# A change to a kernel

A Trainium2 kernel in raw Bass. Each change is traced through the code before it is run; then its result is given, and at the end why.

## The inputs

From the reference program:

~~~python
D_MODEL = 1024
BATCH = 1
SEQ = 256
DEPTH = 2
N_META = 16
EPS = 1e-6
GATE_CLAMP = 1.0 - 1e-6
CONV_DIM = D_MODEL // 2
CONV_K = 31
MLA_HEADS = D_MODEL // 128
Q_RANK = D_MODEL // 4
KV_RANK = D_MODEL // 8
NOPE_DIM = 64
ROPE_DIM = 32
V_DIM = 64
QK_DIM = NOPE_DIM + ROPE_DIM
ROPE_BASE = 10000.0
Q_BLOCK = 128
HGRN_HEADS = D_MODEL // 256
HGRN_DK = 128
HGRN_DV = (D_MODEL // 2) // HGRN_HEADS
HGRN_CHUNK = 64
D_FF = 4 * D_MODEL
N_BRANCH = 3
SPLIT_SIZES = (
    2 * CONV_DIM,
    Q_RANK,
    KV_RANK,
    ROPE_DIM,
    HGRN_HEADS * HGRN_DK,
    HGRN_HEADS * HGRN_DK,
    HGRN_HEADS * HGRN_DV,
    HGRN_HEADS * HGRN_DV,
    N_BRANCH * D_MODEL,
)
SPLIT_POINTS = tuple(int(s) for s in np.cumsum(SPLIT_SIZES)[:-1])
N_IN = int(sum(SPLIT_SIZES))
DEEPNORM_ALPHA = (2.0 * DEPTH) ** 0.25
DEEPNORM_BETA = (8.0 * DEPTH) ** -0.25
LN_EPS = 1e-5
N_ATTN_HEADS = 8
REL_BUCKETS = 32
REL_MAX_DIST = 2048
A_HEADS = 8
A_HEAD_DIM = D_MODEL // 16
A_BLOCK = 128
def setup_inputs(seed=0):
    out = dict(first_inputs(seed))
    for name, value in second_inputs(seed + 1).items():
        if name != "x":
            out[name + "_2"] = value
    return out
def setup_inputs(seed=0):
    import zlib
    import numpy as np
    out = dict(_drawn_inputs(seed))
    spreads = {}
    factors = {'conv_ln_b': 4.386,
     'q_a_norm_g': 3.512,
     'q_norm_g': 3.492,
     'k_norm_g': 3.84,
     'rel_bias_2': 4.632,
     'ab_conv_2': 2.825,
     'ab_head_norm_2': 34.105,
     'c_gate_b_2': 8.0,
     'c_cmp_pos_2': 4.663,
     'moe_br_g_2': 7.07,
     'moe_br_e_2': 26.068}
    for name, (base, spread) in spreads.items():
        noise = np.random.default_rng([zlib.crc32(name.encode()), seed]).standard_normal(out[name].shape)
        drawn = base * np.exp(spread * noise) if base else spread * noise
        out[name] = jnp.asarray(drawn.astype(out[name].dtype))
    for name, factor in factors.items():
        out[name] = (out[name] * factor).astype(out[name].dtype)
    return out
~~~

## The kernel

This version passes the check below. Parts that the changes do not touch are left out, as marked.

~~~python
from contextlib import ExitStack
import numpy as np
import concourse.bass as bass
from concourse import mybir
F32 = mybir.dt.float32
F32R = mybir.dt.float32r
I32 = mybir.dt.int32
ALU = mybir.AluOpType
ACT = mybir.ActivationFunctionType
AX = mybir.AxisListType
D = 1024
KT = D // 128
# ... lines 13 to 32 left out
NEXP, EH = 16, D // 2
GROUP = NEXP // 4
EXPERT_CHUNKS = 12
GROUP_ROWS = GROUP * EXPERT_CHUNKS * 128
NEG = -1e30
A_SCALE, C_SCALE = 64 ** -0.5, 128 ** -0.5
CHUNK = 1024
RING = 4
ROUTED_RING = 6
SPLIT = 4
# ... lines 43 to 57 left out
def weight_stream(i):
# ... lines 59 to 61 left out
        at = np.cumsum([0, 1024, 256, 128, 32, 512, 512, 512, 512, 3072])
        conv, cq, ckv, rope, hq, hf, hi, hg, gate = (w[:, at[j] : at[j + 1]] for j in range(9))
# ... lines 64 to 82 left out
    part = lambda j: w[:, 512 * j : 512 * j + 512]
    out += [feature_chunks(part(0)), feature_chunks(part(1)), token_chunks(part(2))]
    out += [feature_chunks(part(3)), feature_chunks(part(4)), token_chunks(part(5)), feature_chunks(part(6))]
    out += [feature_chunks(i["ab_w_out_2"][0])]
    moe = lambda l: experts(i["moe_w_gate_2"][l], i["moe_w_up_2"][l], i["moe_w_down_2"][l])
    out += [moe(0)]
# ... lines 89 to 96 left out
    out += [padded(w2), feature_chunks(i["c_w_out_2"][0]), moe(1)]
# ... lines 98 to 104 left out
    at, out = 0, {}
# ... lines 106 to 116 left out
CONSTS, NCONST = layout([
    ("ident", 128), ("flip", 128), ("ones", 128), ("causal", 528), ("logcount", 256), ("tri", SB),
    ("cos", T), ("sin", T), ("bucket", 384), ("rank", 4), ("pick", 31), ("eps", 2)])
# ... lines 120 to 122 left out
        at, n = PARAMS[name]
# ... lines 124 to 149 left out
        at = PARAMS[f"rbias{l}"][0]
# ... lines 151 to 161 left out
def constants():
    out = np.zeros((128, NCONST), np.float32)
    def put(name, a, row=0):
        at, n = CONSTS[name]
# ... lines 166 to 184 left out
    put("pick", np.tile(np.eye(31)[15], (128, 1)))
    put("eps", np.tile([EPS, LN_EPS], (128, 1)))
    put("rank", np.tile([4.0, 3.0, 2.0, 1.0], (128, 1)))
    return out
class Lane:
    def __init__(self, eng, step):
        self.eng, self.step, self.count = eng, step, {}
    def __call__(self, ins, sem=None):
        sem = sem or self.step
        n = self.count[sem.name] = self.count.get(sem.name, 0) + 1
        ins.then_inc(sem, 1)
        self.eng.wait_ge(sem, n)
class Splits:
    def __init__(self):
# ... lines 199 to 204 stand in the diff
        if routed:
            m = len(self.routed) % ROUTED_RING
            slot = m if m >= RING else (len(self.slot) - len(self.routed) + m) % RING
            self.routed[n] = routed
        before = self.last.get(slot)
        self.slot.append(slot)
        self.before.append(before)
        self.turn.append(1 if before is None else self.turn[before] + 1)
        self.last[slot] = n
    def limit(self, mark):
        begun, n = self.marks[mark]
        count = min(begun - 1 + SPLIT, len(self.chunks))
        while count and self.chunks[count - 1] > n - 2 + RING and self.before[self.chunks[count - 1]] not in self.known:
            count -= 1
        return count
class Follower:
    def __init__(self, splits, split):
        self.splits, self.split, self.next, self.paused = splits, split, 0, False
        self.ceilings = [splits.first["moe", l, "gate", 0, 0] for l in range(2)] + [len(splits.chunks)]
    def __call__(self, mark):
        while not self.paused and self.next < min(self.splits.limit(mark), self.ceilings[0]):
            self.one()
    def one(self):
        self.split(self.next, self.splits.chunks[self.next])
        self.next += 1
    def to(self, n):
        while self.next < n:
            self.one()
class Banks:
# ... lines 234 to 254 left out
    def freed(self, key):
        return self.free[self.of[key][0]]
    def await_read(self, eng, key):
        b, n = self.of[key]
        eng.wait_ge(self.free[b], n + 1)
def build_program(nc, stream, params, consts, x_in, out, scratch):
    n_chunks = stream.shape[0] // 128
    with ExitStack() as ctx:
# ... lines 263 to 265 left out
        def sem(name):
            if name not in sems:
                sems[name] = ctx.enter_context(nc.semaphore(name))
            return sems[name]
        ring = sb("ring", RING, CHUNK)
        W_HI = sb("W_HI", SPLIT, CHUNK, dtype=F32R)
        W_LO = sb("W_LO", SPLIT, CHUNK, dtype=F32R)
# ... lines 273 to 283 left out
        size = 212000 // 4 - ((RING + 2 * SPLIT) * CHUNK + 5 * KT * T + 8 * TP + NPAR + NCONST + 16 * 256 + 2 * TP + 264 + 120 + 64)
# ... lines 285 to 292 left out
        with ExitStack() as parts:
# ... lines 294 to 298 left out
            for l in range(DEPTH):
                width = T - first_column(l)
                row = -(-width // 64) * 64
                with ExitStack() as phase:
                    for tile, name, n in ((F1_HI, "F1_HI", FH), (F1_LO, "F1_LO", FH), (FN_HI, "FN_HI", KT), (FN_LO, "FN_LO", KT)):
                        tile.append(sb(f"{name}{l}", n, row, dtype=F32R, stack=phase)[:, :, :width])
                    F1.append(sb(f"F1{l}", 4, width, stack=phase))
                    assert 2 * (KT + FH) * row + 4 * width <= size
            with ExitStack() as phase:
# ... lines 308 to 316 left out
                SLOTG = sb("SLOTG", 3 * GROUP, stack=phase)
# ... lines 318 to 381 left out
        VC = at_region(2, 128)
        CG = at_region(2, 24)
        BLK = [b.rearrange("p (i n) -> p i n", i=32) for b in (at_region(960), MIX[:, :, :].rearrange("p k t -> p (k t)")[:, :960])]
        CHID = BC
        def par(name, rows=128):
            at, n = PARAMS[name]
            return PAR[:rows, at : at + n]
        def cst(name, lo=0, n=None, rows=128):
            at, w = CONSTS[name]
            return CST[:rows, at + lo : at + lo + (w if n is None else n)]
        def ones(k, m):
            return cst("ones", 0, m, k)
        ident = lambda k: cst("ident", 0, k, k)
        HT = XT[:, :, N_META:T]
# ... lines 396 to 402 stand in the diff
            return ring[:, s, :] if s < RING else SQ[:, CHUNK * (s - RING) : CHUNK * (s - RING) + CHUNK]
        block = ctx.enter_context(nc.Block())
        SCHEDULE = schedule()
        @block.tensor
        def _(pe):
            state = {"n": 0, "held": None, "release": []}
            keys = {}
            def filled(done):
                splits.marks[keys.pop(done.name)] = (len(splits.chunks), state["n"])
            def mm(dst, w, x, start=True, stop=True, done=None):
                if isinstance(w, tuple):
                    mm(dst, w[0], x[0], start, False)
                    mm(dst, w[0], x[1], False, False)
                    mm(dst, w[1], x[0], False, stop, done)
                    return
                ins = nc.tensor.matmul(dst, w, x, start=start, stop=stop, skip_group_check=True)
                if done is not None:
                    ins.then_inc(done, 1)
                    filled(done)
                elif state["release"]:
                    ins.then_inc(state["release"].pop(0), 1)
            def turn(dst, src, k, done=None):
                ins = nc.tensor.transpose(dst, src, ident(k))
                if done is not None:
                    ins.then_inc(done, 1)
# ... lines 428 to 434 stand in the diff
                state["release"] += [state["held"]] if state["held"] is not None else []
                state["held"] = split_used if split else w_used
# ... lines 437 to 443 stand in the diff
            def take(*key, bank=None):
                dst = banks.take(pe, key, bank)
                keys[banks.filled(key).name] = key
                return dst, banks.filled(key)
            def project(key, x, n=T, chunks=1, ready=None):
                dst, done = take(*key)
                for c in range(chunks):
                    w = chunk(isinstance(x(0), tuple))
                    for k in range(KT):
                        last = c == chunks - 1 and k == KT - 1
                        if ready is not None:
                            ready(8 * c + k)
                        mm(dst[:, :n], columns(w, 128 * k, 128), x(8 * c + k), c + k == 0, last, done if last else None)
            def tokens(key, x, tiles):
                dsts = [take(*key, i) for i in range(len(tiles))]
                for c in range(4):
                    w = chunk(isinstance(x(0, 0, 128), tuple))
                    splits.marks[(*key, "chunks")] = (len(splits.chunks), state["n"])
                    for i, (lo, n) in enumerate(tiles):
                        for k in range(2):
                            last = c == 3 and k == 1
                            mm(dsts[i][0][:n, :], x(2 * c + k, lo, n), columns(w, 512 * k, 512),
                               c + k == 0, last, dsts[i][1] if last else None)
            def half_projects(key, x, n, parts=range(4), ready=None):
                for c in parts:
                    w = chunk(isinstance(x(0), tuple))
# ... lines 470 to 483 left out
            def start():
                dst, done = take("bucket_bias")
                mm(dst[:HEADS, :384], PAR[:BUCKETS, PARAMS["rel"][0] : PARAMS["rel"][0] + HEADS], cst("bucket", rows=BUCKETS), done=done)
# ... lines 487 to 492 left out
            def till(name, before):
                return lambda k: pe.wait_ge(sem(name), before + k + 1)
# ... lines 495 to 561 left out
            def row_sums(key, x, rows, heads, lo=0, hi=None):
# ... lines 563 to 565 left out
                for h in range(lo, heads if hi is None else hi):
                    mm(dst[:heads, :T], cst("pick", 15 - h, heads, rows), x(h), h == 0, h == heads - 1, done if h == heads - 1 else None)
            def spread(key, row, rows, heads, roots):
                dst, done = take(*key)
                mm(dst[:rows, :T], ident(heads)[:, row : row + 1].to_broadcast([heads, rows]), roots[:heads, :T], done=done)
# ... lines 571 to 582 left out
            def mla_q(l):
                pe.wait_ge(sem("latents"), 2 * l + 1)
                for g in range(2):
                    w = chunk()
# ... lines 587 to 590 left out
            def mla_kv(l):
                pe.wait_ge(sem("latents"), 2 * l + 2)
                w = chunk()
# ... lines 594 to 646 left out
            def ff2(l, half):
                at = first_column(l)
                for m in range(KT):
                    project(("ff2", l, half, m), lambda k: (F1_HI[l][:, k, :], F1_LO[l][:, k, :]), T - at, chunks=2,
# ... lines 651 to 681 left out
            def a_scores(h):
# ... lines 683 to 685 left out
                rows = slice(64 * (h % 2), 64 * (h % 2) + 64)
                for i in range(2):
                    dst, done = take("a", h, i)
                    mm(dst[:, : 128 * i + 128], AQ[rows, h // 2, 128 * i : 128 * i + 128], AK[rows, h // 2, : 128 * i + 128], done=done)
            def turn_probs(key, ready, count, p):
                pe.wait_ge(sem(ready), count)
# ... lines 692 to 727 left out
            def y_out(l):
                def ready(k):
                    if l:
                        banks.await_read(pe, ("c_pv", k))
                    elif k < 4:
# ... lines 733 to 740 left out
            def mean_part(r, k):
# ... lines 742 to 744 left out
                banks.await_read(pe, ("moe", r // 2, "total", k // 2) if r % 2 else ("y_out", r // 2, k))
# ... lines 746 to 752 left out
            def router_rows(l):
# ... lines 754 to 762 left out
                pe.wait_ge(sem("before"), l + 1)
# ... lines 764 to 768 left out
                    dst, done = take("router", l, i, bank=i)
                    turn(dst[:, :20], LOGITS[:, 128 * i : 128 * i + 128], 20, done)
            def token_rows(l, i):
                for h in range(2):
                    dst, done = take("x_tok", l, i, h, bank=4 + 2 * i + h)
                    for k in range(4):
                        pe.wait_ge(sem("ln_done"), KT * 2 * l + 4 * h + k + 1)
                        turn(dst[:, 128 * k : 128 * k + 128], HT[:, 4 * h + k, 128 * i : 128 * i + 128], 128, done if k == 3 else None)
            def order(l):
                pe.wait_ge(sem("group_chosen"), l + 1)
                dst, done = take("counts", l, bank=2)
                mm(dst[:, 0:8], ones(128, 128), MS[:, 32:40])
                mm(dst[:, 8:16], BEF[:, :], MS[:, 32:40], done=done)
                for i in range(2):
                    token_rows(l, i)
# ... lines 784 to 790 stand in the diff
                pe.wait_ge(sem("expert_gates"), 2 * l + 2)
                dst, done = take("gates_turned", l, bank=4)
                for i in range(2):
                    turn(dst[:4, 128 * i : 128 * i + 128], SM[:, 232 + 4 * i : 236 + 4 * i], 128, done if i else None)
            def gates_spread(l):
                banks.await_read(pe, ("gates_turned", l))
                for p in range(2):
                    dst, done = take("gate_rows", l, p, bank=6 + p)
                    for j in range(2):
                        mm(dst[:, 256 * j : 256 * j + 256], ident(4)[:, 2 * p + j : 2 * p + j + 1].to_broadcast([4, 128]), GATT[:4, :], done=done if j else None)
            def gather(l, k):
                if k == 0:
                    pe.wait_ge(sem("slots_chosen"), l + 1)
                    for i in range(2):
                        for h in range(2):
                            banks.await_read(pe, ("x_tok", l, i, h))
                for p, tile in enumerate((XK_HI, XK_LO)):
                    dst, done = take("gathered", l, p, k, bank=4 + (2 * k + p) % 4)
# ... lines 809 to 821 left out
            def wide(l, part, e, c):
                bank = {"gate": 0 if e < 2 else 4, "up": 6 if e else 2}[part]
                outs = [again("moe", l, part, e, q) if c else take("moe", l, part, e, q, bank=bank + q) for q in range(2)]
                w = expert_chunk(l, part, e, c)
                for k in range(2):
                    if (part, e) == ("gate", 0):
                        pe.wait_ge(sem("x_split"), KT * (2 * l + 2) + 2 * c + k + 1)
                    for j in range(4):
                        dst, done = outs[j // 2]
                        last = c == 3 and k == 1
                        mm(dst[:, 256 * (j % 2) : 256 * (j % 2) + 256], columns(w, 512 * k + 128 * j, 128), x_parts(2 * c + k),
                           c + k == 0 and j % 2 == 0, last, done if last and j % 2 else None)
            def total(l, q):
                return banks.tile(("moe", l, "total", q)), banks.filled(("moe", l, "total", q))
            def wide_down(l, e, c):
                if e + c == 0:
                    for q in range(4):
                        take("moe", l, "total", q, bank=4 + q)
                w = expert_chunk(l, "down", e, c)
                pe.wait_ge(sem("hidden"), 2 * (GROUP * l + e) + c // 2 + 1)
                hi, lo = hidden_parts[e]
                for m in range(KT):
                    mm(total(l, m // 2)[0][:, 256 * (m % 2) : 256 * (m % 2) + 256], columns(w, 128 * m, 128), (hi[:, c, :], lo[:, c, :]),
                       e + c == 0 and m % 2 == 0, False)
            def rows(l, part, e, c):
                s = e // GROUP - 1
# ... lines 848 to 853 stand in the diff
                    mm(dst[:, :], (XG_HI[:, 2 * c + k, at], XG_LO[:, 2 * c + k, at]), columns(w, 512 * k, 512), c + k == 0, last, done if last else None)
            def rows_turn(l, e):
                banks.await_read(pe, ("moe", l, "up", e))
                dst, done = take("moe", l, "turned", e, bank=2)
                for c in range(4):
                    turn(dst[:, 128 * c : 128 * c + 128], HS[:, 128 * c : 128 * c + 128], 128, done if c == 3 else None)
            def rows_down(l, e, c):
                s, first = e // GROUP - 1, e % GROUP + c == 0
                outs = [take("moe", l, "rows", s, h, bank=1 + 2 * h) if first else again("moe", l, "rows", s, h) for h in range(2)]
                w = expert_chunk(l, "down", e, c)
                if c == 0:
                    banks.await_read(pe, ("moe", l, "turned", e))
                for h, (dst, done) in enumerate(outs):
                    last = e % GROUP == GROUP - 1 and c == 3
                    mm(dst[:, :], (HS_HI[:, c, :], HS_LO[:, c, :]), columns(w, 512 * h, 512), first, last, done if last else None)
            def scatter(l, s):
                for m in range(KT):
                    if m % 4 == 0:
                        banks.await_read(pe, ("moe", l, "rows", s, m // 4))
# ... lines 873 to 876 left out
            def moe_lead(l):
                splits.marks["moe", l, "start"] = (len(splits.chunks), state["n"])
                for c in range(4):
                    wide(l, "gate", 0, c)
                for c in range(4):
                    wide(l, "up", 0, c)
# ... lines 883 to 888 left out
                for c in range(4):
                    wide(l, "gate", 1, c)
# ... lines 891 to 905 left out
            def compress(s):
                pe.wait_ge(sem("blocks"), s + 1)
                dst, done = take("c_hidden", s)
                for c in range(8):
                    w = chunk()
# ... lines 911 to 913 left out
            def compress2():
                w = chunk()
# ... lines 916 to 971 left out
            steps = locals()
            for name, *args in SCHEDULE:
                if name in steps:
                    steps[name](*args)
                splits.marks["step", name, *args] = (len(splits.chunks), state["n"])
            splits.known = frozenset(splits.chunks)
# ... lines 978 to 985 left out
        def _(act):
            lane = Lane(act, sem("scalar_step"))
            def split(s, n):
                act.wait_ge(arrived[splits.slot[n]], 16 * splits.turn[n])
                if s >= SPLIT:
                    act.wait_ge(split_used, s - SPLIT + 1)
                lane(nc.scalar.activation(W_HI[:, s % SPLIT, :], ring_slot(n), ACT.Copy), split_hi)
            follow = Follower(splits, split)
            def fn(dst, src, f, sem_=None, **kw):
                lane(nc.scalar.activation(dst, src, f, **kw), sem_)
            def fn_free(dst, src, f, key, **kw):
                nc.scalar.activation(dst, src, f, **kw).then_inc(banks.freed(key), 1)
                banks.await_read(act, key)
                follow(key)
            def wait_bank(*key):
                return banks.await_(act, key)
            def evacuate(key, dst, n=T, f=ACT.Copy, rows=128, **kw):
                fn_free(dst, wait_bank(*key)[:rows, :n], f, key, **kw)
            def root(key, dst, n, count, rows=128, eps=0):
                evacuate(key, dst, n, ACT.Sqrt, rows, scale=1.0 / count, bias=cst("eps", eps, 1, rows))
# ... lines 1006 to 1018 left out
            def norm(r):
                if r == 0:
                    act.wait_ge(sem("x_loaded"), 16)
                for k in range(KT):
                    if r % 2:
                        banks.await_read(act, ("mix_out", r // 2, k))
                    elif r:
# ... lines 1026 to 1043 left out
            def hgrn_rows(l):
                for i, (_, n) in enumerate(TOK1):
                    evacuate(("hi_rows", l, i), HV[:n, i, :], 512, rows=n)
# ... lines 1047 to 1055 left out
            def gate(l, b, m):
                if b == 2:
                    banks.await_read(act, ("branch", l, 0, m))
                elif l:
# ... lines 1060 to 1096 left out
            def mla_q(l):
                for h in range(HEADS):
                    evacuate(("q", l, h), QH[:QK, h, :], rows=QK)
            def mla_kv(l):
                for h in range(HEADS):
                    evacuate(("k", l, h), KH[:NOPE, h, :], rows=NOPE)
                for i, (_, n) in enumerate(TOK1):
                    evacuate(("v", l, i), MV[:n, i, :], 512, rows=n)
# ... lines 1105 to 1140 left out
            def ff2(l, half):
                for m in range(KT):
                    wait_bank("ff2", l, half, m)
                    follow(("ff2", l, half, m))
# ... lines 1145 to 1158 left out
            def y_chunks():
                follow.paused = False
                follow.to(splits.marks["step", "y_out", 0][0] - (KT - 1) + 2)
# ... lines 1162 to 1180 left out
            def turned(key, dst, before):
                src = wait_bank(*key)
                if before is not None:
                    wait_bank(*before)
# ... lines 1185 to 1189 left out
            def b_scores(h):
                if h == 0:
                    follow.paused = True
# ... lines 1193 to 1229 left out
            def abreast(l, *step):
                follow.to(min(splits.marks["step", step[0], l, *step[1:]][0] + SPLIT - 1, splits.first["moe", l, "last"] + 1))
            def moe_lead(l):
                first = lambda part, e, c=0: splits.first["moe", l, part, e, c]
                ahead = SPLIT - 1
                follow.to(first("gate", 0) + 2)
                x_tok_high(l, 0)
                follow.to(first("gate", 0) + 3)
                x_tok_high(l, 1)
                follow.to(first("gate", 0) + 5)
# ... lines 1240 to 1245 left out
                follow.to(first("up", 0) + ahead)
                for q in range(2):
                    evacuate(("moe", l, "gate", 0, q), SGM[:, 2 * q : 2 * q + 2, :], 512, ACT.Silu)
                for k in range(KT):
                    follow.to(first("up" if k < 4 else "gate", k // 4, k % 4) + 1 + ahead)
# ... lines 1251 to 1255 left out
                    evacuate(("gathered", l, 0, k), XG_HI[:, k, :], 384)
                    if k == 1:
                        evacuate(("gates_turned", l), GATT[:4, :], 256, rows=4)
# ... lines 1259 to 1262 left out
            def gate_out(l, e):
                for q in range(2):
                    act.wait_ge(sem("hidden"), 2 * (GROUP * l + e - 1) + q + 1)
                    evacuate(("moe", l, "gate", e, q), SGM[:, 2 * q : 2 * q + 2, :], 512, ACT.Silu)
            def wide(l, part, e, c):
                if (part, c) == ("gate", 3):
                    abreast(l, "wide", part, e, c)
                    gate_out(l, e)
            def rows(l, part, e, c):
                if (part, c) == ("gate", 3):
                    abreast(l, "rows", part, e, c)
                    evacuate(("moe", l, "gate", e), SGB[:, :], 512, ACT.Silu)
            def rows_turn(l, e):
                abreast(l, "rows_turn", e)
                fn(HS_HI[:, :, :], wait_bank("moe", l, "turned", e)[:, :].rearrange("p (c n) -> p c n", c=4), ACT.Copy, sem("rows_hi"))
            def rows_down(l, e, c):
                if (e % GROUP, c) == (GROUP - 1, 3):
                    abreast(l, "rows_down", e, c)
                    s = e // GROUP - 1
                    for h in range(2):
                        src = wait_bank("moe", l, "rows", s, h)[:, :].rearrange("p (c n) -> p c n", c=4)
                        fn(slot_rows(XG_HI, s)[:, 4 * h : 4 * h + 4, :], src, ACT.Copy, sem("rows_out_hi"))
            def moe_done(l):
                follow.to(splits.first["moe", l, "last"] + 1)
                follow.ceilings.pop(0)
            def c_in():
# ... lines 1289 to 1294 left out
                follow(("c_v", "chunks"))
# ... lines 1296 to 1306 left out
            def compress2():
                for s in range(2):
                    src = wait_bank("c_hidden_turned", s)[:, :64].rearrange("p (j n) -> p j n", j=2)[:, :, :30]
                    fn_free(CHID[:, 2 * s + 1, :64].rearrange("p (j n) -> p j n", j=2)[:, :, :30], src, ACT.Copy, ("c_hidden_turned", s))
                    for g in range(1 + s):
                        if s == 0:
                            evacuate(("c_cmp", s, g), KC[:, :], 30)
                        else:
                            evacuate(("c_cmp", s, g), VC[:15, g, :], 128, rows=15)
            def c_scores(h):
                for part, pieces in enumerate((((0, 1), (0, 2)), ((1, 1), (1, 2)), ((0, 0), (1, 0)))):
                    c_exps(h, 6 + 3 * (h - 3) + part + 1, pieces)
# ... lines 1319 to 1333 left out
            def c_turn_windows(h):
                before = ("c_pv", h - 2) if h >= 2 else None
                for b in range(2):
                    turned(("c_turned", h, b), PT[2 * (h % 2) + b], before)
            def c_turn_compressed(h):
                evacuate(("c_turned", h, 2), PCT[h % 2][:15, :], 256, rows=15)
            def c_values(h):
                fn(X_HI[:, h, :], wait_bank("c_pv", h)[:, :256], ACT.Copy, sem("c_high"))
                follow(("c_pv", h))
            steps = locals()
            for name, *args in SCHEDULE:
                follow.paused = name in ("blocks", "compress", "compress2", "c_windows", "c_compressed", "c_norm_windows", "c_turn_windows")
                if name in steps:
                    steps[name](*args)
                follow(("step", name, *args))
        @block.vector
# ... lines 1350 to 1355 stand in the diff
            def tt(dst, a, b, op, done=None):
                lane(nc.vector.tensor_tensor(dst, a, b, op), done)
            def ts(dst, a, s1, s2, op0, op1=None, done=None):
                ins = nc.vector.tensor_scalar(dst, a, s1, s2, op0) if op1 is None else nc.vector.tensor_scalar(dst, a, s1, s2, op0, op1)
                lane(ins, done)
            def stt(dst, a, s, b, op0, op1, done=None):
                lane(nc.vector.scalar_tensor_tensor(dst, a, s, b, op0, op1), done)
            def ttr(dst, a, b, op0, op1, init, acc, done=None):
                lane(nc.vector.tensor_tensor_reduce(dst, a, b, 1.0, init, op0, op1, acc), done)
            def wait_bank(*key):
                return banks.await_(dve, key)
            def free(ins, *key):
                ins.then_inc(banks.freed(key), 1)
                banks.await_read(dve, key)
                follow(key)
            def split_tile(hi, lo, x, done):
                lane(nc.vector.tensor_copy(hi, x))
                tt(lo, x, hi.bitcast(F32), ALU.subtract, done)
            def mean(key, dst, n, count):
                src = wait_bank(*key)
                free(nc.vector.tensor_scalar(dst, src[:, :n], 1.0 / count, None, ALU.mult), *key)
# ... lines 1377 to 1383 left out
            def start():
# ... lines 1385 to 1391 left out
                tt(ST[:, 8:12], l0, ST[:, 16:20], ALU.subtract)
                tt(ST[:, 12:16], l1, ST[:, 16:20], ALU.subtract, sem("lower_bound_args"))
# ... lines 1394 to 1399 left out
                tt(ST[:, 20:24], ST[:, 8:12], ST[:, 8:12], ALU.subtract)
                tt(ST[:, 24:28], ST[:, 12:16], ST[:, 8:12], ALU.subtract)
# ... lines 1402 to 1408 left out
            def bias():
                for g in range(4):
                    src = wait_bank("bias", g)[:, :].rearrange("p (h c) -> p h c", h=2)
                    mask = bc(cst("causal", 128, 256)[:, None, :], [128, 2, 256])
                    count = bc(cst("logcount")[:, None, :], [128, 2, 256])
                    tt(BIAS_C[:, 2 * g : 2 * g + 2, :], src, mask, ALU.add)
                    free(nc.vector.tensor_tensor(BIAS_A[:, 2 * g : 2 * g + 2, :], src, count, ALU.add), "bias", g)
# ... lines 1416 to 1442 left out
            def conv_norm(l):
                mean(("conv_mean", l), MU[:, :T], T, 512)
                tt(CO[:, :, :], CO[:, :, :], bc(MU[:, None, :T], [128, 4, T]), ALU.subtract, sem("conv_centered"))
# ... lines 1446 to 1461 left out
            def hgrn_prep(l):
# ... lines 1463 to 1477 left out
                tt(k4, bc(s4[:, :, 0:1], [128, 4 * TP // SS, SS]), s4, ALU.subtract, sem("strip_args"))
# ... lines 1479 to 1582 left out
            def ff1(l, half):
                for m in range(FH * half, FH * half + FH):
                    follow(("ff1", l, m))
# ... lines 1586 to 1593 left out
            def b_gates():
# ... lines 1595 to 1599 left out
                stt(ROWS[:4, 6, :], ROWS[:4, 3, :], 0.0, ROWS[:4, 5, :], ALU.min, ALU.subtract)
                lane(nc.vector.tensor_tensor_scan(ROWS[:4, 7, :], bc(cst("ones", 0, 1, 4), [4, 256]), ROWS[:4, 6, :], 0.0, ALU.mult, ALU.add))
                tt(ROWS[:4, 0, :], ROWS[:4, 4, :], ROWS[:4, 7, :], ALU.subtract)
# ... lines 1603 to 1622 left out
            def masked_max(key, p, src, bias_, acc, first=None):
                if first is not None:
                    wait_bank(*first)
# ... lines 1626 to 1643 left out
            def b_scores(h):
                if h == 0:
                    follow.paused = True
# ... lines 1647 to 1667 left out
            def y_chunks():
                follow.paused = False
                follow.to(splits.marks["step", "y_out", 0][0] - (KT - 1) + 2)
            def b_mean(g):
# ... lines 1672 to 1674 left out
                tt(y, y, AQ[:, pair, :], ALU.subtract, sem("b_centered"))
# ... lines 1676 to 1691 left out
            def c_split(h):
                dve.wait_ge(sem("c_high"), h + 1)
                src = wait_bank("c_pv", h)
                free(nc.vector.tensor_tensor(X_LO[:, h, :], src[:, :256], X_HI[:, h, :].bitcast(F32), ALU.subtract), "c_pv", h)
# ... lines 1696 to 1699 left out
            def layer_norm(r):
                mean(("ln_mean", r), MU[:, :256], 256, D)
                for k in range(KT):
                    tt(HT[:, k, :], HT[:, k, :], MU[:, :256], ALU.subtract, sem("ln_centered"))
# ... lines 1704 to 1708 left out
                ts(BEF[:, :], cst("causal", 256, 128), 0.0, None, ALU.is_lt, done=sem("before"))
                ts(MS[:, 20:24], cst("rank"), -float(GROUP_ROWS), 4.0 * GROUP_ROWS, ALU.mult, ALU.add)
# ... lines 1711 to 1722 left out
            def first_of(dst, x, top, scratch_, done=None):
                s4 = [128, 2, 4]
                tt(scratch_, x, bc(top, s4), ALU.is_equal)
                tt(scratch_, scratch_, bc(cst("rank")[:, None, :], s4), ALU.mult)
# ... lines 1727 to 1739 left out
            def order(l):
                src = wait_bank("counts", l)
                free(nc.vector.tensor_copy(MS[:, 48:64], src[:, 0:16]), "counts", l)
# ... lines 1743 to 1746 left out
                tt(MS[:, 8:12], MS[:, 8:12], cst("rank"), ALU.mult)
# ... lines 1748 to 1750 left out
                tt(MS[:, 28:32], MS[:, 20:24], MS[:, 24:28], ALU.subtract)
# ... lines 1752 to 1758 left out
                tt(slot, bc(own[:, :, 0:1], [128, 4, 4]), own, ALU.subtract)
# ... lines 1760 to 1769 left out
            def x_low(l, tiles):
                for k in tiles:
                    dve.wait_ge(sem("x_hi"), KT * l + k + 1)
                    tt(X_LO[:, k, :], HT[:, k, :], X_HI[:, k, :].bitcast(F32), ALU.subtract, sem("x_split"))
            def x_tok_low(l, i):
                for h in range(2):
# ... lines 1776 to 1778 left out
                    free(nc.vector.tensor_tensor(XK_LO[:, i, at], src[:, :], XK_HI[:, i, at].bitcast(F32), ALU.subtract), "x_tok", l, i, h)
            def expert_weights(l):
# ... lines 1781 to 1792 left out
                tt(RT[:, 46:48], RT[:, 52:54], RT[:, 50:52], ALU.subtract, sem("top_gap"))
# ... lines 1794 to 1804 left out
            def wide_hidden(l, e, q):
                at = slice(2 * q, 2 * q + 2)
                hi, lo = hidden_parts[e]
                src = wait_bank("moe", l, "up", e, q)[:, :].rearrange("p (j n) -> p j n", j=2)
                banks.await_read(dve, ("moe", l, "gate", e, q))
                free(nc.vector.tensor_tensor(HE[:, at, :], src, SGM[:, at, :], ALU.mult), "moe", l, "up", e, q)
                tt(HE[:, at, :], HE[:, at, :], bc(GB[:, e : e + 1, :], [128, 2, 256]), ALU.mult)
                split_tile(hi[:, at, :], lo[:, at, :], HE[:, at, :], sem("hidden"))
            def rows(l, part, e, c):
                if (part, c) == ("up", 3):
                    abreast(l, "rows", part, e, c)
                    src = wait_bank("moe", l, "up", e)
                    banks.await_read(dve, ("moe", l, "gate", e))
                    g = e - GROUP
                    free(nc.vector.scalar_tensor_tensor(HS[:, :], src[:, :], SLOTG[:, g : g + 1], SGB[:, :], ALU.mult, ALU.mult), "moe", l, "up", e)
            def rows_turn(l, e):
                abreast(l, "rows_turn", e)
                dve.wait_ge(sem("rows_hi"), (NEXP - GROUP) * l + e - GROUP + 1)
                src = wait_bank("moe", l, "turned", e)[:, :].rearrange("p (c n) -> p c n", c=4)
                free(nc.vector.tensor_tensor(HS_LO[:, :, :], src, HS_HI[:, :, :].bitcast(F32), ALU.subtract), "moe", l, "turned", e)
            def rows_down(l, e, c):
                if (e % GROUP, c) == (GROUP - 1, 3):
                    abreast(l, "rows_down", e, c)
                    s = e // GROUP - 1
                    for h in range(2):
                        dve.wait_ge(sem("rows_out_hi"), 6 * l + 2 * s + h + 1)
                        src = wait_bank("moe", l, "rows", s, h)[:, :].rearrange("p (c n) -> p c n", c=4)
                        hi, lo = (slot_rows(tile, s)[:, 4 * h : 4 * h + 4, :] for tile in (XG_HI, XG_LO))
                        free(nc.vector.tensor_tensor(lo, src, hi.bitcast(F32), ALU.subtract), "moe", l, "rows", s, h)
# ... lines 1834 to 1840 left out
            def abreast(l, *step):
                follow.to(min(splits.marks["step", step[0], l, *step[1:]][0] + SPLIT - 1, splits.first["moe", l, "last"] + 1))
            def moe_lead(l):
                first = lambda part, e, c=0: splits.first["moe", l, part, e, c]
                ahead = SPLIT - 1
                x_low(l, range(2))
                follow.to(first("gate", 0) + 1)
                x_low(l, range(2, 4))
                follow.to(first("gate", 0) + 2)
                x_low(l, range(4, KT))
                follow.to(first("gate", 0) + 3)
                x_tok_low(l, 0)
                follow.to(first("gate", 0) + 4)
                x_tok_low(l, 1)
                follow.to(first("gate", 0) + 5)
                expert_weights(l)
                for k in range(KT):
                    if k == 4:
                        follow.to(first("gate", 1) + ahead)
                        banks.await_read(dve, ("gate_rows", l, 1))
                        wide_hidden(l, 0, 0)
                        follow.to(first("gate", 1) + 1 + ahead)
                        wide_hidden(l, 0, 1)
                    follow.to(first("up" if k < 4 else "gate", k // 4, k % 4) + 1 + ahead)
                    src = wait_bank("gathered", l, 1, k)
                    free(nc.vector.tensor_copy(XG_LO[:, k, :], src[:, :384]), "gathered", l, 1, k)
            def hidden(l, e, q):
                abreast(l, "hidden", e, q)
                wide_hidden(l, e, q)
            def moe_done(l):
                follow.to(splits.first["moe", l, "last"] + 1)
                for q in range(4):
                    src = wait_bank("moe", l, "total", q)[:, :].rearrange("p (k n) -> p k n", k=2)
                    x = HT[:, 2 * q : 2 * q + 2, :]
                    ins = nc.vector.scalar_tensor_tensor(x, x, ALPHA, src, ALU.mult, ALU.add)
                    free(ins, "moe", l, "total", q)
                follow.ceilings.pop(0)
# ... lines 1878 to 1946 left out
                if 1 in branches:
                    for i in range(2):
                        n = 128 * i + 128
                        p = PAIRS[h % 3][:, :, i, :n]
                        tt(p, p, bc(SM[:, s + 2 + i : s + 6 : 2][:, :, None], [128, 2, n]), ALU.mult, sem("c_probs") if i else None)
                if 0 in branches:
                    p = PC[h % 3][:, :, :15]
                    tt(p, p, bc(SM[:, s : s + 2, None], [128, 2, 15]), ALU.mult, sem("c_probs"))
            steps = locals()
            for name, *args in SCHEDULE:
                follow.paused = name in ("blocks", "compress", "compress2", "c_windows", "c_compressed", "c_norm_windows", "c_turn_windows")
                if name in steps:
                    steps[name](*args)
                follow(("step", name, *args))
# ... lines 1961 to 1966 stand in the diff
                    for k in range(KT):
                        w = par(f"router{l}")[:, 20 * k : 20 * k + 20]
                        lane(nc.gpsimd.tensor_scalar(w, w, par(f"lng0_{l}")[:, k : k + 1], None, ALU.mult), sem("router_scaled") if k == 7 else None)
            def conv_taps(l):
                banks.await_read(pool, ("conv_a", l, 3))
                product = HKK[:, 0, :T]
                for i in range(CONV_K):
                    x, w, b = tap(l, 3, i)
                    if i == 0:
                        lane(nc.gpsimd.tensor_scalar(CO[:, 3, :], x, w, b, ALU.mult, ALU.add))
                    else:
                        lane(nc.gpsimd.tensor_scalar(product, x, w, None, ALU.mult))
                        lane(nc.gpsimd.tensor_tensor(CO[:, 3, :], product, CO[:, 3, :], ALU.add), sem("conv_out3") if i == CONV_K - 1 else None)
            def hgrn_args(l, i):
# ... lines 1981 to 1985 left out
                shape = [128, 8, 4, SB]
                b = HB[:, :, lo : lo + SB]
                ref = b.rearrange("p h (j f) -> p j h f", f=SS)[:, :, :, 0:1]
                lane(nc.gpsimd.tensor_tensor(qq, bc(b[:, None, :, :], shape), bc(ref, shape), ALU.subtract), None if i else sem("decay_args"))
                if i:
                    kk = d[:, 1024 : 1024 + 4 * lo].rearrange("p (h s) -> p h s", h=4)
                    lane(nc.gpsimd.tensor_tensor(kk, bc(HB[:, :, lo : lo + 1], [128, 4, lo]), HB[:, :, :lo], ALU.subtract), sem("decay_args"))
            def ff1(l, half):
                for m in range(FH * half, FH * half + FH):
                    banks.await_read(pool, ("ff1", l, m))
                    x = F1[l][:, m % 4, :]
                    lane(nc.gpsimd.tensor_tensor(x, x, x, ALU.mult), sem("squared"))
            def ab_in():
                banks.await_(pool, ("aq", 0))
# ... lines 2000 to 2007 stand in the diff
            sp.dma_start(CST[:, :], consts).then_inc(sem("loaded"), 16)
# ... lines 2009 to 2024 stand in the diff
                l, g, c = splits.routed[n]
                if l not in begin:
                    begin[l] = 128 * n
                    sp.wait_ge(sem("order"), l + 1)
                if (l, g) not in group_at:
                    group_at[l, g] = sp.value_load(ORD[0:1, g : g + 1], min_val=0, max_val=3 * GROUP_ROWS)
                load(n, group_at[l, g] + (begin[l] + 128 * c))
            for k in range(KT):
                sp.wait_ge(sem("ln_done"), KT * 3 + k + 1)
                sp.dma_start(out[:, k, :], HT[:, k, :]).then_inc(sem("stored"), 16)
            sp.wait_ge(sem("stored"), 16 * KT)
def experts_order(l):
    row = lambda part, e: [("rows_down" if part == "down" else "rows", l, *(() if part == "down" else (part,)), e, c) for c in range(4)]
    wide = lambda part, e: [("wide", l, part, e, c) for c in range(4)]
    down = lambda e: [("wide_down", l, e, c) for c in range(4)]
    hidden = lambda e: [("hidden", l, e, q) for q in range(2)]
    s = [("moe_lead", l)] + row("gate", GROUP) + row("up", GROUP) + wide("up", 1) + [("rows_turn", l, GROUP)]
    pending = hidden(1)
    for e in range(GROUP + 1, NEXP):
        s += row("gate", e)
        if e < 3 * GROUP:
            n = e - GROUP - 1
            between = (wide("gate", 2) + wide("up", 2) + wide("gate", 3) + wide("up", 3))[(16 * n) // 6 : (16 * n + 16) // 6]
        else:
            n = 4 * (e - 3 * GROUP)
# ... lines 2050 to 2052 left out
        s += [("rows_turn", l, e)]
        pending = [h for u in (2, 3) if ("wide", l, "up", u, 3) in between for h in hidden(u)]
        if e > 3 * GROUP and e < 3 * GROUP + 3:
            s += [("scatter", l, e - 3 * GROUP - 1)]
    return s + down(3)[2:3] + row("down", NEXP - 1) + down(3)[3:] + [("scatter", l, 2), ("moe_done", l)]
# ... lines 2058 to 2132 left out
~~~

## The check

Each version is built for the chip and then run in the instruction-level simulator with its race detector on. The run must end, and the outputs must be finite and agree with the reference within bounds. A version can fail by a data race, a semaphore race, a deadlock, NaN or inf, wrong values, a read of memory that it has not written, or a refusal by the build. The simulator fills memory that was never written with NaN and refuses most reads of bytes that still belong to an earlier tile. The race detector takes semaphore waits and drains, with what follows from them, as order. Queue order serves between TensorE's matmuls and transposes, except in the row-tile case below; on another engine it does not order a compute instruction's write after an earlier compute instruction's read, whatever the distance. It also counts as data races, when nothing orders them, two engines on one PSUM bank and 32-partition quadrant, reads included; two matmuls from different row tiles of one tiling mode into one bank and quadrant; and two Pool instructions in which different Q7 cores both read or both write the same 16 partitions, the cores being counted from each operand's start partition. A wait on an engine's compute instruction covers its earlier compute instructions. Most reads of SBUF or PSUM bytes last written under another tensor's name are refused, padding included.

## Change 1, to the kernel above

~~~diff
--- before.py
+++ after.py
@@ -199,6 +199,7 @@
         self.chunks, self.marks, self.known = [], {}, ()
         self.first, self.routed = {}, {}
         self.slot, self.turn, self.before, self.last = [], [], [], {}
+        self.by_pool = []
     def place(self, routed):
         n = len(self.slot)
         slot = n % RING
@@ -396,7 +397,7 @@
         LOGITS = SQ[:20, 2048:2304]
         banks = Banks(psum, [sem(f"bank_full{b}") for b in range(8)], [sem(f"bank_free{b}") for b in range(8)])
         arrived = [sem(f"weights_arrived{s}") for s in range(ROUTED_RING)]
-        w_used, split_hi, split_lo, split_used = (sem(n) for n in ("weights_used", "split_hi", "split_lo", "split_used"))
+        w_used, split_hi, split_lo, split_pool, split_used = (sem(n) for n in ("weights_used", "split_hi", "split_lo", "split_pool", "split_used"))
         splits = Splits()
         def ring_slot(n):
             s = splits.slot[n]
@@ -428,7 +429,7 @@
                     filled(done)
             def columns(w, lo, n):
                 return tuple(p[:, lo : lo + n] for p in w) if isinstance(w, tuple) else w[:, lo : lo + n]
-            def chunk(split=False, routed=None):
+            def chunk(split=False, routed=None, by_pool=False):
                 n = state["n"]
                 splits.place(routed)
                 state["n"] += 1
@@ -437,7 +438,8 @@
                 if split:
                     i = len(splits.chunks)
                     splits.chunks.append(n)
-                    pe.wait_ge(split_lo, i + 1)
+                    splits.by_pool.append(by_pool)
+                    pe.wait_ge(split_pool if by_pool else split_lo, splits.by_pool.count(by_pool))
                     return W_HI[:, i % SPLIT, :], W_LO[:, i % SPLIT, :]
                 pe.wait_ge(arrived[splits.slot[n]], 16 * splits.turn[n])
                 return ring_slot(n)
@@ -784,7 +786,7 @@
             def expert_chunk(l, part, e, c):
                 splits.first["moe", l, part, e, c] = splits.first["moe", l, "last"] = len(splits.chunks)
                 at = EXPERT_CHUNKS * (e % GROUP) + 4 * ("gate", "up", "down").index(part)
-                return chunk(True, (l, e // GROUP, at + c))
+                return chunk(True, (l, e // GROUP, at + c), by_pool=(at + c) % 4 == 3)
             def again(*key):
                 return banks.tile(key), banks.filled(key)
             def gates_turn(l):
@@ -848,6 +850,9 @@
                 key = ("moe", l, part, e)
                 dst, done = again(*key) if c else take(*key, bank=(0, 2)[part == "up"])
                 w = expert_chunk(l, part, e, c)
+                if (part, e, c) == ("gate", GROUP, 0):
+                    for p in range(2):
+                        banks.await_read(pe, ("gathered", l, p, KT - 1))
                 for k in range(2):
                     at = slice(128 * s, 128 * s + 128)
                     last = c == 3 and k == 1
@@ -1350,6 +1355,8 @@
         def _(dve):
             lane = Lane(dve, sem("vector_step"))
             def split(s, n):
+                if splits.by_pool[s]:
+                    return
                 dve.wait_ge(split_hi, s + 1)
                 lane(nc.vector.tensor_tensor(W_LO[:, s % SPLIT, :], ring_slot(n), W_HI[:, s % SPLIT, :].bitcast(F32), ALU.subtract), split_lo)
             follow = Follower(splits, split)
@@ -1961,6 +1968,17 @@
         @block.gpsimd
         def _(pool):
             lane = Lane(pool, sem("gpsimd_step"))
+            def split(s, n):
+                if not splits.by_pool[s]:
+                    return
+                pool.wait_ge(split_hi, s + 1)
+                lane(nc.gpsimd.tensor_tensor(W_LO[:, s % SPLIT, :], ring_slot(n), W_HI[:, s % SPLIT, :].bitcast(F32), ALU.subtract), split_pool)
+            follow = Follower(splits, split)
+            def abreast(l, step):
+                follow.to(min(splits.marks[step][0] + SPLIT - 1, splits.first["moe", l, "last"] + 1))
+            def moe_done(l):
+                follow.to(splits.first["moe", l, "last"] + 1)
+                follow.ceilings.pop(0)
             def start():
                 for l in range(DEPTH):
                     banks.await_(pool, ("router_offset", l))
@@ -2000,8 +2018,11 @@
                 lane(nc.gpsimd.memset(BIN[:, :, 0:3], 0.0), sem("b_padding"))
             steps = locals()
             for name, *args in SCHEDULE:
-                if name in steps:
+                if name in ("moe_lead", "wide", "rows", "rows_turn", "rows_down", "wide_down"):
+                    abreast(args[0], ("step", name, *args))
+                elif name in steps:
                     steps[name](*args)
+                follow(("step", name, *args))
         @block.sync
         def _(sp):
             sp.dma_start(XT[:, :, :], x_in).then_inc(sem("x_loaded"), 16)
@@ -2009,16 +2030,16 @@
             sp.dma_start(PAR[:, :], params).then_inc(sem("loaded"), 16)
             def load(n, row):
                 sp.dma_start(ring_slot(n), stream[bass.ds(row, 128), :]).then_inc(arrived[splits.slot[n]], 16)
-            split_chunks = set(splits.chunks)
-            rank, counts = [], [0, 0]
+            maker = {n: split_pool if by_pool else split_lo for n, by_pool in zip(splits.chunks, splits.by_pool)}
+            rank, counts = [], {}
             for n in range(n_chunks):
-                counts[n in split_chunks] += 1
-                rank.append((n in split_chunks, counts[n in split_chunks]))
+                freed = maker.get(n, w_used)
+                counts[freed.name] = counts.get(freed.name, 0) + 1
+                rank.append((freed, counts[freed.name]))
             group_at, begin = {}, {}
             for n in range(n_chunks):
                 if splits.before[n] is not None:
-                    split_, count = rank[splits.before[n]]
-                    sp.wait_ge(split_lo if split_ else w_used, count)
+                    sp.wait_ge(*rank[splits.before[n]])
                 if n not in splits.routed:
                     load(n, 128 * n)
                     continue
~~~

### Trace

1. Hunks in order.
 - Splits gains the list `by_pool`.
 - A new semaphore `split_pool` is made.
 - `chunk` takes `by_pool`, records it and waits on `split_pool` or `split_lo` with a per-kind count.
 - `expert_chunk` sets `by_pool=(at + c) % 4 == 3`.
 - `rows` adds PE waits on the reads of `("gathered", l, 0/1, 7)`.
 - DVE `split` returns early for Pool chunks.
 - Pool gains `split`, a Follower, `abreast`, `moe_done` and a follow after each step; it reads ring/SQ and W_HI and writes W_LO.
 - SP's `rank` holds (semaphore, count) over three kinds.

2. Which chunks move? `at = 12*(e%4) + 4*index` is always a multiple of 4, so the moved chunks are exactly c=3 of each expert part. Other callers keep `by_pool=False`.
 - PE counts, with first expert index f: chunks f, f+1, f+2 wait `split_lo` at f+1, f+2, f+3. Chunk f+3 waits `split_pool` at 1, f+4 waits `split_lo` at f+4, and f+7 waits `split_pool` at 2.
 - DVE increments `split_lo` only for False entries and Pool increments `split_pool` only for True ones, each in index order. Lane keeps its count per semaphore name, so its own waits agree. Each semaphore has one incrementing engine.

3. Is W_LO slot `s % 4` free when Pool writes it? Pool has `pool.wait_ge(split_hi, s + 1)`. ACT gives that increment after `act.wait_ge(split_used, s - SPLIT + 1)`, so PE has finished chunk s-4. PE had itself waited for the low half of s-4, whether DVE or Pool made it. The write-after-write between DVE and Pool, and ACT's overwrite of W_HI after Pool's read, are ordered by that same chain.

4. Is the source present? ACT waits `arrived[...]` before the Copy that increments `split_hi`, so the DMA precedes Pool's read. Slots 4 and 5 are SQ columns 0 to 2047, under the names the DMA wrote. LOGITS starts at column 2048.

5. Can SP overwrite a slot early? `maker` maps each split n to its semaphore, and `counts[freed.name]` counts in n order, the order in which the engine increments. The wait on `split_pool` covers Pool's read and, through `split_hi`, ACT's. Unsplit chunks still count on `w_used`. Later writers of SQ come after the expert matmuls, which waited for `split_pool`.

6. Is the Pool instruction legal? Both inputs and the output are SBUF, 128 partitions from partition 0, 1024 fp32-sized elements, so every Q7 core stays on its own 16 partitions. Pool touches no PSUM, which the Trainium skill's PSUM page forbids it. The output dtype is F32R, as on DVE; the Trainium skill does not say how Pool rounds into it. A residual kept at plain fp32 would change the product only far below the bound. Sharing the DVE port costs time, and the start quadrants agree.

7. Which orders came for free from DVE's `split_lo` at c=3? This is the main suspicion, because a wait on DVE also covered its earlier instructions. Take XG first, with g the index of wide gate 1 c=3. For k=7 DVE runs `follow.to(first("gate", 1, 3) + 1 + 3)`, doing splits through g+3, and only then writes `XG_LO[:, 7, :]`. Splits g+1 to g+3 are rows gate e=4, c=0..2, so they prove nothing about k=7. Chunk g+4, c=3, formerly did, and it is now Pool's. The added waits at c=0 repair this: banks are 4+14%4=6 (ACT, p=0) and 4+15%4=7 (DVE, p=1). Each engine's k=7 read covers its earlier k, so all of XG_HI and XG_LO is ordered.

8. Can that wait at c=0 hang? ACT and DVE need splits through g+3, and ACT's split g+3 needs `split_used >= g`, which means chunks up to g-1. Chunk g-1 goes from held to release when chunk g is taken, and a matmul of chunk g increments it. PE has issued those matmuls before rows gate 4. Chunk g's own release, on the first matmul after the wait, is not needed. The gather call sites are left out, but DVE's and ACT's k loops expect gather 7 inside `moe_lead`, which precedes rows in the schedule. No cycle.

9. Other PE readers, one by one.
 - `wide` gate 0 waits `x_split` for all eight k, and later wide parts follow it.
 - `wide_down` waits `hidden` for each c.
 - `rows_turn` waits the read of up e, which is the DVE instruction that made HS.
 - `rows_down` waits the read of turned e, which makes HS_LO and follows `rows_hi`.
 - `scatter` waits the rows reads, and `gather` waits `slots_chosen` and the x_tok reads.

 None needs c=3 from DVE.

10. The same question for ACT overwriting what DVE reads.
 - SGB for e: gate e comes after `rows_turn(e-1)` in the schedule, where PE awaited the DVE read of SGB. For e=5, `rows_turn(4)` stands before `row("gate", 5)`.
 - SGM: `gate_out` waits `hidden` for each q.
 - HS_HI for e: PE waits the read of up e, which is later on DVE than the HS_LO subtraction of e-1, and DVE's lane waits make that completion.

 DVE also drops some `split_hi` waits, but its reads of SGM, SGB, HS_HI and XG_HI each carry their own wait. `hidden_parts` and some schedule lines are left out; what is shown does not hang on a c=3 split.

11. Pool's progress.
 - Before the experts its `follow` only skips False entries, and the ceiling holds it at the first gate chunk.
 - At `moe_lead` `abreast` takes it to that step's mark + 3, waiting only on `split_hi`.
 - Middle trip: after `rows` with mark M, Pool has covered through M+2, past the next chunk M.
 - Last trip: `min(..., last + 1)` stops at the layer's end, then `moe_done` pops the ceiling. For layer 1 the same happens with the second ceiling.

 Every `("step", ...)` mark is set by PE, whose body is traced first. `hidden` and `scatter` add no chunks. Pool's printed other steps (`start`, `conv_taps`, `hgrn_args`, `ff1`, `ab_in`) are not expert work, so Pool cannot block an expert chunk behind a later one.

12. Weighing. No fault was followed to a failure. The riskiest access is the PE read of XG_LO at k=7 by rows gate 4 c=3, and `banks.await_read(pe, ("gathered", l, p, KT - 1))` closes it. What remains is an implicit order in left-out lines, or Pool's F32R output being refused. The forecast is a pass.

Verdict before the run: it passes the check (chance of passing: 86 in 100).

### Result

The version passed the check. It also gave the right result on a Trainium2 chip.

## Why change 1 passed

A near version failed with a data race:

~~~text
RaceCondition: Single-core race (core 0)
READ(XG_LO) without proper synchronization with prior op WRITE(XG_LO) which is DVE instruction #1455, but this READ is only synchronized with DVE instructions through #1454.
Prior Instruction I-21973 : DVE TensorCopy wait:S[bank_full7]>=77 out=[dt.float32r@XG_LO_set+2688:[[3072, 128], [1, 384]]] in=[dt.float32@psum_set+3584:[[4096, 128], [1, 384]]]  update:S[bank_free7]++1
[cut]
~~~

From that version to this one:

~~~diff
--- before.py
+++ after.py
@@ -851,4 +851,7 @@
                 dst, done = again(*key) if c else take(*key, bank=(0, 2)[part == "up"])
                 w = expert_chunk(l, part, e, c)
+                if (part, e, c) == ("gate", GROUP, 0):
+                    for p in range(2):
+                        banks.await_read(pe, ("gathered", l, p, KT - 1))
                 for k in range(2):
                     at = slice(128 * s, 128 * s + 128)
~~~

It could most easily have broken at PE's first read of `XG_LO[:, 7, :]`, in the rows matmuls of expert 4, chunk c=3. With g the index of wide gate 1, c=3, DVE finishes its splits through g+3, then copies gather 7 into `XG_LO`. Rows gate 4 takes chunks g+1 to g+4. Its waits on `split_lo` for g+1 to g+3 cover nothing after split g+3. Before the change the split of g+4 was DVE's, came after the copy, and so ordered it. Now Pool makes that split and follows only ACT.

`banks.await_read(pe, ("gathered", l, p, KT - 1))` restores the order: for p=1 it waits for the read that DVE's copy signals.

The near version lacks exactly that block. Its message names DVE TensorCopy I-21973 writing at +2688 = 7 × 384 from bank 7 = 4 + 15 % 4, that is k=7, p=1. The read, which by the code is PE's, is synchronized only through DVE #1454 while the copy is #1455; #1454 is likely the split of g+3.

`XG_HI` had another chain: ACT writes k=7 before its `split_hi` of g+4, which Pool awaits before `split_pool`. The rule, from the check and the message, is that a wait on an engine's compute instruction covers that one and its earlier compute instructions, not later ones.

The trace in hindsight. Step 7 decided it: it found that splits g+1 to g+3 prove nothing about k=7, that g+4 had carried the order, and that the added wait replaces it, with banks 6 and 7 counted correctly.

Step 11 has one false phrase, "waiting only on `split_hi`": after each split Pool's `lane` also waits on its own `split_pool`, which is harmless. Step 10 misnames a wait: the HS_LO subtraction does not go through `lane` but through `free`, whose `banks.await_read(dve, key)` gives the completion, so its conclusion stands.

Step 6 left Pool's F32R output open and guessed about its rounding; the build, the simulator and the right result on the chip settle that it is accepted and accurate enough here. Steps 8 and 10 leaned on left-out lines for the gather calls and `hidden_parts`, step 11 on those of `scatter`, and step 5 on unseen later writers of SQ.

To carry over. When work moves from one engine to another, list every other write of the old engine that the consumer's wait on that work also covered, and check that each is still covered by another wait before its first read.
